# A change to a kernel

A Trainium2 kernel in Tile for eight cores. Each change is traced through the code before it is run; then its result is given, and at the end why.

## The inputs

From the reference program:

~~~python
D_MODEL = 1024
BATCH = 1
SEQ = 256
DEPTH = 2
CHUNK = 64
MEM_LEN = 256
D_MIX = D_MODEL
D_POOL = D_MIX // 4
D_SCONV = (D_MIX - D_POOL) // 2
D_CONF = D_MIX - D_POOL - D_SCONV
POOL_WINDOWS = (2, 4, 8, 16)
N_POOL_GROUPS = len(POOL_WINDOWS)
POOL_GROUP = D_POOL // N_POOL_GROUPS
SCONV_WIDTH = 3
CONF_WIDTH = 31
SPLITS = (D_POOL, D_POOL + D_SCONV, D_POOL + 2 * D_SCONV, D_POOL + 3 * D_SCONV,
          D_POOL + 3 * D_SCONV + D_CONF)
D_IN = D_POOL + 3 * D_SCONV + 2 * D_CONF
N_MEM_HEADS = 4
MEM_HEAD_DIM = D_MODEL // N_MEM_HEADS
D_FF = 2816
N_EXPERTS = 8
TOP_K = 2
D_FF_EXPERT = 3584
N_DENSE = (DEPTH + 1) // 2
N_MOE = DEPTH // 2
EPS = 1e-6
kernel_name = "hybrid_pool_sconv_conformer_moe_trunk"
_drawn_inputs = setup_float32
def setup_float32(seed: int = 0) -> dict:
    key = jax.random.key(0)
    ks = jax.random.split(key, 32)
    def nrm(k, shape, scale):
        return jax.random.normal(k, shape, dtype=jnp.float32) * scale
    def gain(k, shape):
        return 1.0 + 0.1 * jax.random.normal(k, shape, dtype=jnp.float32)
    L = DEPTH
    return {
        'x': nrm(ks[0], (BATCH, SEQ, D_MODEL), 1.0),
        'mem': nrm(ks[1], (BATCH, MEM_LEN, D_MODEL), 1.0),
        'mix_norm_g': gain(ks[2], (L, D_MODEL)),
        'w_in': nrm(ks[3], (L, D_MODEL, D_IN), D_MODEL ** -0.5),
        'pool_w': nrm(ks[4], (L, N_POOL_GROUPS, POOL_GROUP, POOL_GROUP), POOL_GROUP ** -0.5),
        'pool_scale': gain(ks[5], (L, D_POOL)),
        'sconv_w': nrm(ks[6], (L, SCONV_WIDTH, D_SCONV), SCONV_WIDTH ** -0.5),
        'conf_w': nrm(ks[7], (L, CONF_WIDTH, D_CONF), CONF_WIDTH ** -0.5),
        'conf_b': nrm(ks[8], (L, D_CONF), 0.02),
        'conf_ln_g': gain(ks[9], (L, D_CONF)),
        'conf_ln_b': nrm(ks[10], (L, D_CONF), 0.02),
        'group_norm_g': gain(ks[11], (L, D_MIX)),
        'w_out': nrm(ks[12], (L, D_MIX, D_MODEL), D_MIX ** -0.5),
        'mem_norm_g': gain(ks[13], (D_MODEL,)),
        'w_mem_kv': nrm(ks[14], (D_MODEL, 2 * D_MODEL), D_MODEL ** -0.5),
        'xattn_norm_g': gain(ks[15], (L, D_MODEL)),
        'w_q': nrm(ks[16], (L, D_MODEL, D_MODEL), D_MODEL ** -0.5),
        'w_o': nrm(ks[17], (L, D_MODEL, D_MODEL), D_MODEL ** -0.5),
        'ffn_norm_g': gain(ks[18], (L, D_MODEL)),
        'w_gu_dense': nrm(ks[19], (N_DENSE, D_MODEL, 2 * D_FF), D_MODEL ** -0.5),
        'w_down_dense': nrm(ks[20], (N_DENSE, D_FF, D_MODEL), D_FF ** -0.5),
        'w_router': nrm(ks[21], (N_MOE, D_MODEL, N_EXPERTS), D_MODEL ** -0.5),
        'w_gu_moe': nrm(ks[22], (N_MOE, N_EXPERTS, D_MODEL, 2 * D_FF_EXPERT), D_MODEL ** -0.5),
        'w_down_moe': nrm(ks[23], (N_MOE, N_EXPERTS, D_FF_EXPERT, D_MODEL), D_FF_EXPERT ** -0.5),
        'final_norm_g': gain(ks[24], (D_MODEL,)),
    }
def setup_float32(seed=0):
    import zlib
    import numpy as np
    out = dict(_drawn_inputs(seed))
    spreads = {}
    factors = {'xattn_norm_g': 2.779}
    for name, (base, spread) in spreads.items():
        noise = np.random.default_rng([zlib.crc32(name.encode()), seed]).standard_normal(out[name].shape)
        drawn = base * np.exp(spread * noise) if base else spread * noise
        out[name] = __import__('jax').numpy.asarray(drawn.astype(out[name].dtype))
    for name, factor in factors.items():
        out[name] = (out[name] * factor).astype(out[name].dtype)
    return out
def setup_inputs():
    return {k: jnp.asarray(v).astype(jnp.bfloat16) for k, v in setup_float32(0).items()}
~~~

## The kernel

This version passes the check below. Parts that the changes do not touch are left out, as marked.

~~~python
import contextlib
import numpy as np
import concourse.bass as bass
import concourse.tile as tile
from concourse import mybir
BF = mybir.dt.bfloat16
F32 = mybir.dt.float32
ACT = mybir.ActivationFunctionType
ALU = mybir.AluOpType
AX = mybir.AxisListType
G8 = [list(range(8))]
M8 = ("core_a", "core_b", "hbm")
EPS = 1e-6
D, T = 1024, 256
FF = 2816
FE = 3584
KB = 1024
WINDOW = 6
S_FEW, S_MANY = 88, 112
S_MORE = ((112, 128), (240, 16))
def input_shard_spec():
    return {
# ... lines 23 to 35 left out
NJ = 416
NCB = NJ + 128 + 128 + 256 + 2
def _consts_bf():
    ident = np.zeros((128, NJ), np.float32)
    ident[:, 160:288] = np.eye(128)
    tri = np.triu(np.ones((128, 128), np.float32), 1)
    ones = np.ones((128, 128), np.float32)
    iota = np.tile(np.arange(256, dtype=np.float32)[None, :], (128, 1))
    ind1 = np.zeros((128, 2), np.float32)
    ind1[64:96, 0] = 1.0
    ind1[0:48, 1] = 1.0
    return np.concatenate([ident, tri, ones, iota, ind1], axis=1)
def _pool_mats():
    m = np.zeros((4, 128, 2, 256), np.float32)
    for g, w in enumerate((2, 4, 8, 16)):
        a = np.zeros((256, 256), np.float32)
        for t in range(256):
            lo = max(0, t - w + 1)
            a[lo:t + 1, t] = 1.0 / min(t + 1, w)
            a[t, t] -= 1.0
        m[g] = a.reshape(2, 128, 256).transpose(1, 0, 2)
    return m
def kernel(tc, ins, outs):
# ... lines 59 to 63 left out
    ET = mybir.EngineType
    with tc.sbuf_pool(name="pp", bufs=1) as pp, tc.sbuf_pool(name="big", bufs=1) as big, \
            tc.psum_pool(name="ps", bufs=5) as psp, \
            tc.manual_schedule(engines={ET.PE, ET.Activation, ET.DVE}), contextlib.ExitStack() as stack:
        V, A, PE, P_ = nc.vector, nc.scalar, nc.tensor, nc.gpsimd
        tt, stt, ts = V.tensor_tensor, V.scalar_tensor_tensor, V.tensor_scalar
        act, mm = A.activation, PE.matmul
        def ps(shape, dt=F32, name="ps"):
            return psp.tile(shape, dt, name=name, tag="ps", bufs=5)
        def pl_(shape, dt=F32, name="pl"):
            return psp.tile(shape, dt, name=name, tag="lg", bufs=2)
        class Region:
            def __init__(self, base, size):
                self.base, self.size, self.cur = base, size, 0
            def reset(self, cur=0):
                self.cur = cur
            def __call__(self, shape, dt, name):
                n = int(np.prod(shape[1:])) * (4 if dt == F32 else 2)
                n = (n + 31) // 32 * 32
                assert self.cur + n <= self.size, (name, self.cur, n, self.size)
                t = big.tile(shape, dt, name=name, offset=self.base + self.cur)
                self.cur += n
                return t
        RA = Region(0, 80 * KB)
        RD = Region(112 * KB, 40 * KB)
        W = Region(152 * KB, 16 * KB)
        A.preload_act_table_set("natural_log_exp_and_others")
        CB = pp.tile([128, NCB - NJ], BF, name="CB")
        IDT = pp.tile([128, NJ], BF, name="IDT")
        CF = pp.tile([128, 2], F32, name="CF")
# ... lines 94 to 100 left out
        wmp = psp.tile([128, 512], F32, name="wmp", tag="wm", bufs=1)
        def warm(n, w=None):
            w = CB[:, 0:512] if w is None else w
            for _ in range(n):
                mm(wmp[:], w[:, 0:128], w, start=True, stop=True)
        bulk = []
        win = [WINDOW]
        def wrow(dst, src):
            i = nc.sync.dma_start(dst, src)
            if len(bulk) >= WINDOW + 8:
                tc.add_manual_dep(i.ins, bulk[-win[0]].ins.name,
                                  mybir.DependencyInfo(mybir.DependencyClass.Sync, mybir.DependencyReason.DATA),
                                  reason="bounds the bytes queued ahead of an exchange")
            bulk.append(i)
# ... lines 115 to 118 left out
        VR = RA([64, 128], BF, "VR")
        VA = RA([8, 128], BF, "VA")
        CW = RA([62, 384], BF, "CW")
        CFB = [R([1, 384], BF, f"CFB{l}") for l, R in ((0, RA), (1, RD))]
# ... lines 123 to 127 left out
        xalls = [pp.tile([128, 8, 288], BF, name=f"xall{i}") for i in range(2)]
        for t in xalls:
            V.memset(t[:, :, 0:32], 0.0)
        rx0 = pp.tile([128, 8, 256], BF, name="rx0")
        rx1 = pp.tile([128, 8, 256], BF, name="rx1")
        S8s = [pp.tile([128, 8, 2], F32, name=f"S8{i}") for i in range(2)]
        S16 = pp.tile([128, 8, 4], F32, name="S16")
        yc_all = pp.tile([128, 8, 96], BF, name="yc_all")
        cc = stack.enter_context(tc.collective(
            replica_groups=G8, sems=27,
            shared_outs=[xalls[0][:, :, 32:288], xalls[1][:, :, 32:288], rx0[:], rx1[:], S8s[0][:], S8s[1][:], S16[:], yc_all[:]]))
        sems = list(cc.sems)
        P_.dma_start(VA[:], ins["mix_norm_g"][0:1, :].rearrange("l (k p) -> (l k) p", p=128))
# ... lines 141 to 143 left out
        def vrow(key, ap, n, c0=0, w=128, eng=None, at=None):
            r = nrow[0] if at is None else at
            (eng or P_).dma_start(VR[r:r + n, c0:c0 + w], ap)
            if at is None:
                rows[key] = r
                nrow[0] += n
# ... lines 150 to 163 left out
        def load_wc(l, R):
            w = ins["w_in"][l, :, :].rearrange("(k p) c -> p k c", p=128)
            Wc[l] = []
            for k2 in range(4):
                t = R([128, 2, 768], BF, f"wc{l}{k2}")
                if l == 0:
                    wrow(t[:], w[:, 2 * k2:2 * k2 + 2, 1408:2176])
                else:
                    for i in range(2):
                        wrow(t[:, i, :], w[:, 2 * k2 + i, 1408:2176])
                Wc[l].append(t)
        def load_wab(l, R):
            w = ins["w_in"][l, :, :].rearrange("(k p) c -> p k c", p=128)
            Wab[l] = R([128, 8, 144], BF, f"wab{l}")
            for i, base in enumerate((256, 640, 1024)):
                wrow(Wab[l][:, :, 48 * i:48 * i + 48], w[:, :, bass.ds(sp_pid * 48 + base, 48)])
            Wp[l] = R([128, 8, 64], BF, f"wp{l}")
            wrow(Wp[l][:], w[:, :, bass.ds((sp_pid // 2) * 64, 64)])
            PW[l] = R([64, 32], BF, f"pw{l}")
            wrow(PW[l][:], ins["pool_w"][l, 0, :, :])
        def load_out(l, R):
            wo = ins["w_out"][l, :, :]
            Woc[l] = R([128, 3, 128], BF, f"woc{l}")
            wrow(Woc[l][:], wo[640:1024, :].rearrange("(k p) c -> p k c", p=128))
            Woab[l] = R([96, 8, 128], BF, f"woab{l}")
            wrow(Woab[l][0:48, :, :], wo[256:640, :].rearrange("(r p) c -> p r c", p=48))
            wrow(Woab[l][64:96, :, :], wo[0:256, :].rearrange("(r p) c -> p r c", p=32))
        def load_attn(l, R):
            Wq[l] = R([128, 8, 256], BF, f"wq{l}")
            for k in range(0, 8, 2):
                wrow(Wq[l][:, k:k + 2, :], ins["w_q"][l, k * 128:(k + 2) * 128, :].rearrange("(k p) c -> p k c", p=128))
            Wo[l] = R([128, 8, 128], BF, f"wo{l}")
            for k in range(0, 8, 4):
                wrow(Wo[l][:, k:k + 4, :].rearrange("p (h j) c -> p h (j c)", j=2),
                     ins["w_o"][l, k * 128:(k + 4) * 128, :].rearrange("(h p j) c -> p h (j c)", p=128, j=2))
# ... lines 199 to 211 left out
        PM = RD([128, 2, 256], BF, "PM")
# ... lines 213 to 239 left out
        wrt = pp.tile([128, 8, 8], BF, name="wrt")
        wr8 = pp.tile([128, D], BF, name="wr8", tag="y")[0:8, :]
        wrow(wr8, ins["w_router"][0, :, :].rearrange("(k p) e -> k (p e)", p=128))
        def router_weights():
            p = ps([128, 8, 8], BF)
            for e in range(8):
                PE.transpose(p[:, e, :], wr8.rearrange("k (p e) -> k p e", e=8)[:, :, e], IDT[0:8, 160:168])
            V.tensor_copy(wrt[:], p[:].rearrange("p e k -> p k e"))
        wgu = ins["w_gu_moe"][0, 0, :, :].rearrange("(k p) c -> p k c", p=128)
        wdn = ins["w_down_moe"][0, 0, :, :].rearrange("(k p) c -> p k c", p=128)
        GW, DW = {}, {}
        SLOT = {0: 5, 1: 6, 2: 0, 3: 1, 4: 2, 5: 3, 6: 4}
        def load_gu(j):
            t = big.tile([128, 2, 8, 512], BF, name=f"gw{j}", offset=SLOT[j] * 16 * KB)
            for b in range(2):
                for k in range(8):
                    wrow(t[:, b, k, :], wgu[:, k, b * FE + j * 512:b * FE + (j + 1) * 512])
            GW[j] = t
        def load_dn(j):
            t = big.tile([128, 4, D], BF, name=f"dw{j}", offset=(112 + 8 * j) * KB)
            for i in range(4):
                for h in range(2):
                    wrow(t[:, i, h * 512:(h + 1) * 512], wdn[:, 4 * j + i, h * 512:(h + 1) * 512])
            DW[j] = t
# ... lines 264 to 266 left out
        def rsqrt(dst, src, n):
            act(dst, src, ACT.Ln, bias=epsc[0:src.shape[0], :], scale=1.0 / n)
            act(dst, dst, ACT.Exp, scale=-0.5)
        def sigmoid_of(dst, src):
            act(dst, src, ACT.Exp, scale=-1.0)
            act(dst, dst, ACT.Ln, bias=1.0)
            act(dst, dst, ACT.Exp, scale=-1.0)
        def send(dst, src, pat, a2a=False):
            sem = sems.pop(0)
            inc = cc.remote_dma_broadcast_einops(dst, src, remote_sem=sem, **{"rearrange" if a2a else "repeat": pat})
            return sem, inc, dst
        def recv(*tokens):
            for sem, inc, dst in tokens:
                cc.wait_inc(sem, inc, acquire=[dst])
        def rms_stats(src, o):
            ss = pp.tile([128, 2], F32, name="ss", bufs=2)
            act(o[:, 0, :], src[:, 0, :], ACT.Square, accum_out=ss[:, 0:1])
            stt(o[:, 1, :], src[:, 1, :], 1.0, src[:, 1, :], ALU.mult, ALU.mult, accum_out=ss[:, 1:2])
            rr = pp.tile([128, 2], F32, name="rr", bufs=2)
            rsqrt(rr[:], ss[:], D)
            return rr
        def transpose_gain(src, dst_fn, gfn, k2, both=True):
            p = ps([128, 2, 256], BF)
            for kk in range(2):
                for n in range(2):
                    k = 2 * k2 + kk
                    PE.transpose(p[:, kk, n * 128:(n + 1) * 128], src[:, n, k * 128:(k + 1) * 128], ident)
            ts(dst_fn(2 * k2), p[:, 0, :], gfn(2 * k2), None, ALU.mult)
            if both:
                act(dst_fn(2 * k2 + 1), p[:, 1, :], ACT.Copy, scale=gfn(2 * k2 + 1))
            else:
                ts(dst_fn(2 * k2 + 1), p[:, 1, :], gfn(2 * k2 + 1), None, ALU.mult)
        VT = pp.tile([128, 64], F32, name="VT")
        def vec(key, i=0, n=1):
            return VT[:, rows[key] + i:rows[key] + i + n]
        warm(6, wz[:])
        rr0 = rms_stats(xt, xn)
        g0 = pp.tile([128, 8], F32, name="g0")
# ... lines 305 to 311 left out
        V.tensor_copy(cw[:], pc[:, :, 0:62])
        warm(4, wz[:])
        for n in range(2):
            ts(xn[:, n, :], xt[:, n, :], rr0[:, n:n + 1], None, ALU.mult)
        for k2 in range(4):
            transpose_gain(xn, lambda k: hpad[:, k, 32:288], lambda k: g0[:, k:k + 1], k2)
        cwx = [RA([128, 31, 3, 32], BF, "cwx0"), RD([128, 31, 3, 32], BF, "cwx1")]
        for ct in range(3):
            V.tensor_copy(cwx[0][:, :, ct, :], cw[:, ct, 0:31].unsqueeze(2).broadcast_to([128, 31, 32]))
        xres = pp.tile([128, T], F32, name="xres")
        xgp = pp.tile([128, T], F32, name="xgp")
        def late_small():
            p = ps([128, 64], BF)
            PE.transpose(p[:], VR[:], IDT[0:64, 160:224])
            V.tensor_copy(VT[:], p[:])
            p = ps([128, 256], BF)
            for n in range(2):
                PE.transpose(p[:, n * 128:(n + 1) * 128], xt[:, n, bass.ds(pe_col, 128)], ident)
            A.copy(xres[:], p[:])
        KT = RD([128, 2, 256], BF, "KT")
        Vm = RD([128, 2, 256], BF, "Vm")
        def mem_pieces():
            mn = big.tile([128, D], BF, name="mn", offset=0)
            mT = big.tile([128, 8, 256], BF, name="mT", offset=4 * KB)
            ms = pp.tile([128, 2], F32, name="ms")
            rm = pp.tile([128, 2], F32, name="rm")
            kp, vp = [None], [None]
            def stats(n):
                act(mn[:], memt[:, n, :], ACT.Square, accum_out=ms[:, n:n + 1])
                if n:
                    rsqrt(rm[:], ms[:], D)
            def tr(k2):
                transpose_gain(memt, lambda k: mT[:, k, :], lambda k: vec("memg", k), k2, False)
            def k_mm(j, k0=0, k1=8):
                if j == 0 and k0 == 0:
                    kp[0] = ps([128, 2, 256])
                for k in range(k0, k1):
                    mm(kp[0][:, j, :], wkv[:, k, j * 128:(j + 1) * 128], mT[:, k, :], start=(k == 0), stop=(k == 7))
            def k_out():
                p = ps([128, 256])
                row_of(p, hilo(rm[:], 2), 128)
                r = pp.tile([128, 256], F32, name="rmr", tag="me")
                A.copy(r[:], p[:])
                for j in range(2):
                    tt(KT[:, j, :], kp[0][:, j, :], r[:], ALU.mult)
            def v_mm(j):
                p = ps([128, 256])
                for k in range(8):
                    mm(p[:], mT[:, k, j * 128:(j + 1) * 128], wkv[:, k, 256:512], start=(k == 0), stop=(k == 7))
                act(Vm[:, j, :], p[:], ACT.Copy, scale=rm[:, j:j + 1])
            return stats, tr, k_mm, k_out, v_mm
        nx = [0]
        def prep_x(gv):
            ts(xgp[:], xres[:], gv, None, ALU.mult)
        def send_x(dp, gv, wn=7):
            xall, S8 = xalls[nx[0] % 2], S8s[nx[0] % 2]
            nx[0] += 1
            xg = pp.tile([128, T], BF, name="xg", tag="xg")
# ... lines 370 to 372 left out
            sq = pp.tile([128, 2, 256], BF, name="sq", tag="dgs")[:, 0, :]
            act(sq, xres[:], ACT.Square)
            warm(3)
            p = ps([128, 2])
            for n in range(2):
                mm(p[:, n:n + 1], sq[:, n * 128:(n + 1) * 128], ones[:, 0:1], start=True, stop=True)
            s1 = pp.tile([128, 2], F32, name="s1")
            V.tensor_copy(s1[:], p[:])
            recv(tx, send(S8[:], s1[:], "R p f -> S p R f"))
            warm(wn)
            return xall, S8
        def s_sum(S8):
            ss = pp.tile([128, 2], F32, name="ssum2", bufs=2)
            V.tensor_reduce(ss[:], S8[:].rearrange("p r n -> p n r"), AX.X, ALU.add)
            return ss
        def hilo(c, n):
            h = pp.tile([128, 2, 4], BF, name="hl", bufs=2)
            V.tensor_copy(h[:, 0, 0:n], c)
            tt(h[:, 1, 0:n], c, h[:, 0, 0:n], ALU.subtract)
            return h[:, :, 0:n]
        def row_of(p, h, M):
            n = h.shape[2]
            for v in range(2):
                for i in range(n):
                    mm(p[:, i * 128:(i + 1) * 128], h[:, v, i:i + 1].broadcast_to([128, M]), ident,
                       start=(v == 0 and i == 0), stop=(v == 1), skip_group_check=True)
        def r_tok(S8):
            rt = pp.tile([128, 2], F32, name="rt", bufs=2)
            rsqrt(rt[:], s_sum(S8)[:], D)
            return rt
        def mixer(l, h, S8, gnext, mem=None):
            wc, wab, wp, pw = Wc[l], Wab[l], Wp[l], PW[l]
            b3 = lambda a: a.unsqueeze(2).broadcast_to([128, 3, 32])
            zg = ps([128, 3, 64])
            za = ps([128, 3, 64])
            def zmm(z, base, k, ct, **kw):
                mm(z[:, ct, 0:62], wc[k // 2][:, k % 2, base + ct * 128:base + (ct + 1) * 128], h[:, k, bass.ds(pe_win, 62)], **kw)
# ... lines 410 to 420 left out
            def zsm(i, k0=0, k1=8):
                if k0 == 0:
                    zs[i] = ps([48, 256], name=f"zs{i}")
                for k in range(k0, k1):
                    mm(zs[i][:], wab[:, k, 48 * i:48 * i + 48], h[:, k, 32:288], start=(k == 0), stop=(k == 7))
# ... lines 426 to 429 left out
            gm = pp.tile([48, 2, 256], F32, name="gm", tag="me")
# ... lines 431 to 435 left out
            if l:
# ... lines 437 to 439 left out
                for v in range(2):
                    for n in range(2):
                        mm(rw[:], hl[:, v, n:n + 1].broadcast_to([128, 128]), IDT[:, bass.ds((pe_win1, pe_win)[n], 62)],
                           start=(v == 0 and n == 0), stop=(v == 1 and n == 1))
                rb = pl_([48, 256], name="rb")
                row_of(rb, hl, 48)
                zar = W([128, 3, 62], F32, "zar")
                A.copy(sg[:], zg[:, :, 0:62])
                A.copy(zar[:], za[:, :, 0:62])
                rwb = rw[:].unsqueeze(1).broadcast_to([128, 3, 62])
                rb1 = W([48, 256], F32, "rb1")
                rb2 = g2
                tt(sg[:], sg[:], rwb, ALU.mult)
                ts(sg[:], sg[:], -44.0, None, ALU.max)
                zsm(2)
                zsm(0)
                A.copy(rb1[:], rb[:])
                sigmoid_of(sg[:], sg[:])
                tt(zar[:], zar[:], rwb, ALU.mult)
# ... lines 459 to 461 left out
            else:
                ts(sg[:], zg[:, :, 0:62], -44.0, None, ALU.max)
                sigmoid_of(sg[:], sg[:])
                zsm(2)
                zsm(0)
                tt(hc[:], za[:, :, 0:62], sg[:], ALU.mult)
                A.copy(gc[:], zs[2][:])
            prod = W([128, 31, 3, 32], BF, "prod")
            cp = pl_([128, 3, 32], name="cp")
# ... lines 471 to 473 left out
            def taps(k0, k1):
                win = bass.AP(tensor=hc[:].tensor, offset=hc[:].offset + k0, ap=[hc[:].ap[0], [1, k1 - k0], [62, 3], [1, 32]])
                tt(prod[:, k0:k1, :, :], win, cwx[l][:, k0:k1, :, :], ALU.mult)
            def up_mm():
                for n in range(2):
                    for k in range(8):
                        mm(up[:, n, :], h[:, k, 32 + 128 * n:160 + 128 * n], wp[:, k, :], start=(k == 0), stop=(k == 7))
            def conv(k0, k1):
                if k0 == 0:
                    for ct in range(3):
                        mm(cp[:, ct, :], CFB[l][0:1, ct * 128:(ct + 1) * 128], ones[0:1, 0:32], start=(ct == 0), stop=False, skip_group_check=True)
                for k in range(k0, k1):
                    mm(cp[:], ident, prod[:, k, :, :], start=False, stop=(k == 30), skip_group_check=True)
            KS = ((0, 11), (11, 21), (21, 31))
# ... lines 488 to 498 left out
            else:
# ... lines 500 to 504 left out
                for k in KS:
                    conv(*k)
            ts(gc[:], vv[:, 0:256], w3[0], None, ALU.mult)
            stt(gc[:], vv[:, 1:257], w3[1], gc[:], ALU.mult, ALU.add)
            stt(gc[:], vv[:, 2:258], w3[2], gc[:], ALU.mult, ALU.add)
# ... lines 510 to 515 left out
            def pool_mm():
                for n in range(2):
                    mm(pl[:], ut[:, n, :], PM[:, n, :], start=(n == 0), stop=(n == 1))
# ... lines 519 to 522 left out
            if l:
                A.copy(plb[:], pl[:])
            else:
                zsm(1, 0, 3)
# ... lines 527 to 539 left out
            def colsum(i):
                for j in range(3):
                    for ct in range(3):
                        mm(vp[:, i, j, :], ones, cq[:, ct, :], start=(ct == 0), stop=(ct == 2))
# ... lines 544 to 548 left out
            def scale_yab():
                ts(yab[:], yraw[:], vec("gnab", l)[0:96, :], None, ALU.mult)
                return send(rx0[0:96, :, :], yab[:], "R p f -> S p R f")
            def norm_c():
                tt(cs[:], cs[:], rs_[:], ALU.mult)
                tt(cs[:], cs[:], b3(vec("lnb", 3 * l, 3)), ALU.add)
                ts(s2g[:], cs[:], -44.0, None, ALU.max)
            def group_stats():
                p = ps([128, 2, 2])
                for n in range(2):
                    mm(p[:, n, :], ysq[:, n * 128:(n + 1) * 128], ind1, start=True, stop=True)
                s2 = W([128, 2, 2], F32, "s2")
                for i, m in enumerate((256, 384)):
                    ts(s2[:, i, :], p[:, :, i], 1.0 / m, None, ALU.mult)
                return send(S16[:], s2[:].rearrange("p a b -> p (a b)"), "R p f -> S p R f")
            def scale_out():
                for ct in range(3):
                    ts(Woc[l][:, ct, :], Woc[l][:, ct, :], vec("gnc", 3 * l + ct), None, ALU.mult)
                prep_x(gnext)
            if l:
                warm(4)
                rsqrt(rs_[:], vp[:, 0, :, :], 384)
                tab = scale_yab()
# ... lines 572 to 574 left out
                tS = group_stats()
                warm(5)
                scale_out()
            else:
# ... lines 579 to 581 left out
                tt(z1, gc[:], zs[1][:], ALU.mult)
                A.copy(ut[:], up[:])
                norm_c()
                mem[1](0)
                pool_mm()
                A.copy(plb[:], pl[:])
                mem[1](1)
                mm(ya[64:96, :], pw[:], plb[:], start=True, stop=True)
                sigmoid_of(s2g[:], s2g[:])
                ts(yraw[64:96, :], ya[64:96, :], vec("psc", l)[64:96, :], None, ALU.mult)
                tab = scale_yab()
                mem[1](2)
                warm(2)
                act(ysq[:], yraw[:], ACT.Square)
            ycb = W([128, 3, 32], BF, "ycb")
            sab = W([128, 4], F32, "sab")
            pas = []
            def pa_mm(n0, n1):
                if n0 == 0:
                    pas.extend(ps([128, 256], name=f"pa{i}") for i in range(2))
                for n in range(n0, n1):
                    i, r = n // 8, n % 8
                    lo, hi = ((64, 96), (0, 48))[i]
                    mm(pas[i][:], Woab[l][lo:hi, r, :], rx0[lo:hi, r, :], start=(r == 0), stop=(r == 7))
            def sab_sum():
                V.tensor_reduce(sab[:], S16[:].rearrange("p r n -> p n r"), AX.X, ALU.add)
            def ln_of(t, n):
                act(t, t, ACT.Ln, bias=epsc[0:t.shape[0], :], scale=1.0 / n)
            def send_c():
                tt(ycb[:], cs[:], rs_[:], ALU.mult)
                return send(yc_all[:], ycb[:].rearrange("p a b -> p (a b)"), "R p f -> S p R f")
            if l:
                recv(tab)
            tt(cs[:], cs[:], s2g[:], ALU.mult)
            act(cq[:], cs[:], ACT.Square)
            if l:
                pa_mm(0, 5)
                colsum(1)
                act(rs_[:], vp[:, 1, :, :], ACT.Ln, bias=epsc, scale=1.0 / 384)
                recv(tS)
                sab_sum()
                ln_of(sab[:], 1)
                act(rs_[:], rs_[:], ACT.Exp, scale=-0.5)
                act(sab[:], sab[:], ACT.Exp, scale=-0.5)
                tyc = send_c()
                pa_mm(5, 14)
            else:
                tS = group_stats()
                mem[1](3)
                scale_out()
                colsum(1)
                mem[2](0)
                rsqrt(rs_[:], vp[:, 1, :, :], 384)
                mem[0](0)
                recv(tab)
                tyc = send_c()
                pa_mm(0, 8)
                recv(tS)
                sab_sum()
                rsqrt(sab[:], sab[:], 1)
                pa_mm(8, 13)
            hl = hilo(sab[:], 4)
            p2 = [ps([128, 256]) for _ in range(2)]
            for i in range(2):
                row_of(p2[i], hl[:, :, 2 * i:2 * i + 2], 128)
            pa_mm(14 if l else 13, 16)
            rab = pp.tile([128, 2, 256], F32, name="rab", tag="me")
            rbb = pp.tile([128, 2, 256], BF, name="rbb", tag="dgs")
            for i in range(2):
                A.copy(rab[:, i, :], p2[i][:])
                tt(rbb[:, i, :], pas[i][:], rab[:, i, :], ALU.mult)
            if mem:
                mem[0](1)
            recv(tyc)
            ycv = yc_all[:].rearrange("p r (c t) -> p r c t", c=3)
            dp = pl_([128, 256], name="dp")
            for ct in range(3):
                mm(dp[:].rearrange("p (r t) -> p r t", r=8), Woc[l][:, ct, :], ycv[:, :, ct, :], start=(ct == 0), stop=False, skip_group_check=True)
            for i in range(2):
                mm(dp[:], ident, rbb[:, i, :], start=False, stop=(i == 1), skip_group_check=True)
            return dp
        def attention(l, xall, S8, gnext, mid=None):
            qp = [ps([128, 128]) for _ in range(2)]
            qT = W([128, 2, 128], BF, "qT")
            for j in range(2):
                for k in range(8):
                    mm(qp[j][:], Wq[l][:, k, j * 128:(j + 1) * 128], xall[:, k, bass.ds(pe_half + 32, 128)], start=(k == 0), stop=(k == 7))
            V.tensor_copy(qT[:, 0, :], qp[0][:])
            A.copy(qT[:, 1, :], qp[1][:])
            rsc = W([128, 1], F32, "rsc")
            V.tensor_reduce(rsc[:], S8[:, :, bass.ds(dv_half, 1)].rearrange("p r n -> p n r"), AX.X, ALU.add)
            act(rsc[:], rsc[:], ACT.Ln, bias=epsc, scale=1.0 / D)
            act(rsc[:], rsc[:], ACT.Exp, scale=-0.5, bias=CF[:, 1:2])
            sp_ = ps([128, 256])
            for j in range(2):
                mm(sp_[:], qT[:, j, :], KT[:, j, :], start=(j == 0), stop=(j == 1))
            mx = W([128, 1], F32, "mx")
            V.tensor_reduce(mx[:], sp_[:], AX.X, ALU.max)
            nrsc = W([128, 1], F32, "nrsc")
            ts(nrsc[:], rsc[:], -1.0, None, ALU.mult)
            nb = W([128, 1], F32, "nb")
            tt(nb[:], mx[:], nrsc[:], ALU.mult)
            E = W([128, 256], BF, "E")
            ssum = W([128, 1], F32, "ssum")
            act(E[:], sp_[:], ACT.Exp, bias=nb[:], scale=rsc[:], accum_out=ssum[:])
            if mid:
                mid()
            else:
                warm(7)
            ri = W([128, 1], F32, "ri")
            V.reciprocal(ri[:], ssum[:])
            dgr = W([128, 128], BF, "dgr")
            ts(dgr[:], ident, ri[:], None, ALU.mult)
            pt = [ps([128, 128]) for _ in range(2)]
            pT = W([128, 2, 128], BF, "pT")
            for j in range(2):
                mm(pt[j][:], E[:, j * 128:(j + 1) * 128], dgr[:], start=True, stop=True)
            V.tensor_copy(pT[:, 0, :], pt[0][:])
            A.copy(pT[:, 1, :], pt[1][:])
            op = [ps([128, 128]) for _ in range(2)]
            for j in range(2):
                for m in range(2):
                    mm(op[j][:], Vm[:, m, :].rearrange("p (q j) -> p q j", j=2)[:, :, j], pT[:, m, :], start=(m == 0), stop=(m == 1))
            oT = W([128, 2, 128], BF, "oT")
            V.tensor_copy(oT[:, 0, :], op[0][:])
            A.copy(oT[:, 1, :], op[1][:])
            to = send(rx1[:], oT[:].rearrange("p a b -> p (a b)"), "R p f -> S p R f")
            prep_x(gnext)
            warm(10)
            recv(to)
            ov = rx1[:].rearrange("p (h n) (j t) -> p h n j t", n=2, j=2)
            dp = pl_([128, 256], name="dp")
            for hd in range(4):
                for j in range(2):
                    mm(dp[:].rearrange("p (n t) -> p n t", n=2), Wo[l][:, 2 * hd + j, :], ov[:, hd, :, j, :],
                       start=(hd == 0 and j == 0), stop=(hd == 3 and j == 1))
            return dp
        def reduce_scatter(trs, gnext, n=11):
            prep_x(gnext)
            warm(n)
            recv(trs)
            dp = pl_([128, 256], name="dp")
            for r in range(8):
                mm(dp[:], ident, rx0[:, r, :], start=(r == 0), stop=(r == 7))
            return dp
        def ffn_dense(xall, S8, gnext):
            actT = W([128, 3, 256], BF, "actT")
            rbb = W([128, 256], BF, "rbb16")
            g = W([128, 3, 256], F32, "g")
            gb = W([128, 3, 256], BF, "gb")
            e = W([128, 3, 256], F32, "e")
            eb = W([128, 3, 256], BF, "eb")
            PJ = (128, 128, 96)
            def zmm(b, j, z, k0=0, k1=8):
                for k in range(k0, k1):
                    mm(z[0:PJ[j], :], wgd[:, k, b * 352 + j * 128:b * 352 + j * 128 + PJ[j]], xall[:, k, 32:288], start=(k == 0), stop=(k == 7))
                return z
            zg = [zmm(0, 0, ps([128, 256])), ps([128, 256])]
            zmm(0, 1, zg[1], 0, 4)
            p = pl_([128, 256], name="rbp")
            rt = r_tok(S8)
            A.copy(g[:, 0, :], zg[0][:])
            row_of(p, hilo(rt[:], 2), 128)
            rb = pp.tile([128, 256], F32, name="rbf", tag="me")
            A.copy(rb[:], p[:])
            zmm(0, 1, zg[1], 4, 8)
            zg.append(zmm(0, 2, ps([128, 256])))
            zu = [zmm(1, j, ps([128, 256]) if j < 2 else pl_([128, 256], name="zu2")) for j in range(3)]
            def gate(j):
                M = PJ[j]
                if j == 0:
                    tt(g[:, 0, :], g[:, 0, :], p[:], ALU.mult)
                else:
                    tt(g[0:M, j, :], zg[j][0:M, :], rb[0:M, :], ALU.mult)
                ts(gb[0:M, j, :], g[0:M, j, :], -44.0, None, ALU.max)
                act(e[0:M, j, :], gb[0:M, j, :], ACT.Exp, scale=-1.0)
                act(e[0:M, j, :], e[0:M, j, :], ACT.Ln, bias=1.0)
                act(eb[0:M, j, :], e[0:M, j, :], ACT.Exp, scale=-1.0)
            def mult(j):
                M = PJ[j]
                tt(gb[0:M, j, :], gb[0:M, j, :], rbb[0:M, :], ALU.mult)
                tt(gb[0:M, j, :], gb[0:M, j, :], eb[0:M, j, :], ALU.mult)
                tt(actT[0:M, j, :], zu[j][0:M, :], gb[0:M, j, :], ALU.mult)
            gate(0)
            V.tensor_copy(rbb[:], rb[:])
            gate(1)
            gate(2)
            for j in range(3):
                mult(j)
            pt8 = W([128, 8, 256], BF, "pt8")
            pd = {}
            def down(m, js):
                if m not in pd:
                    pd[m] = ps([128, 256])
                for j in js:
                    mm(pd[m][:], wdd[0:PJ[j], j, m * 128:(m + 1) * 128], actT[0:PJ[j], j, :], start=(j == 0), stop=(j == 2))
            for m in range(4):
                down(m, (0, 1))
            for m in range(8):
                down(m, (2,) if m < 4 else (0, 1, 2))
                p = pd[m]
                if m % 2:
                    A.copy(pt8[:, m, :], p[:])
                else:
                    V.tensor_copy(pt8[:, m, :], p[:])
            return reduce_scatter(send(rx0[:], pt8[:], "R p S f -> S p R f", a2a=True), gnext)
        def moe(xall, S8):
            lp = ps([128, 2, 16])
            for n in range(2):
                for k in range(8):
                    mm(lp[:, n, 0:8], xall[:, k, 32 + n * 128:160 + n * 128], wrt[:, k, :], start=(k == 0), stop=(k == 7))
            lg = pp.tile([128, 2, 9], F32, name="lg")
            m8 = pp.tile([128, 2, 8], F32, name="m8")
            msk = W([128, 2], BF, "msk")
            mskf = pp.tile([128, 2], F32, name="mskf")
            msk8 = pp.tile([128, 2, 8], BF, name="msk8")
            V.tensor_copy(lg[:, :, 0:8], lp[:, :, 0:8])
            V.tensor_copy(lg[:, :, 8:9], lg[:, :, bass.ds(dv_pid, 1)])
            for n in range(2):
                V.max(m8[:, n, :], lg[:, n, 0:8])
            tt(msk[:], lg[:, :, 8], m8[:, :, 1], ALU.is_ge)
            tt(mskf[:], lg[:, :, 8], m8[:, :, 1], ALU.is_ge)
            for n in range(2):
                P_.tensor_scalar(msk8[:, n, :], lg[:, n, 0:8], m8[:, n, 1:2], None, ALU.is_ge)
            xtok = W([128, 2, D], BF, "xtok")
            rs = W([128, 128], F32, "rs_tok")
            S = S_MANY
            P = pp.tile([128, 2, 128], BF, name="P", tag="P")
            Pg = pp.tile([128, 2, 128], BF, name="Pg")
            pos = pp.tile([128, 2], F32, name="pos")
            rt = pp.tile([128, 2], F32, name="rt", bufs=2)
            tps = [[None, None], [None, None]]
            def tok(n, h):
                p = tps[n][h] = ps([128, 512], BF)
                for k in range(4):
                    PE.transpose(p[:, k * 128:(k + 1) * 128], xall[:, 4 * h + k, 32 + n * 128:160 + n * 128], ident)
            tok(0, 1)
            tok(0, 0)
            pp_ = pl_([128, 4])
            mm(pp_[:, 0:1], tri, msk[:, 0:1], start=True, stop=True)
            mm(pp_[:, 1:2], tri, msk[:, 1:2], start=True, stop=False)
            mm(pp_[:, 1:2], ones, msk[:, 0:1], start=False, stop=True)
            tok(1, 1)
            tok(1, 0)
            A.copy(xtok[:, 0, 512:], tps[0][1][:])
            V.tensor_copy(pos[:], pp_[:, 0:2])
            for n in range(2):
                ts(P[:, n, 0:S], iota[:, 0:S], pos[:, n:n + 1], mskf[:, n:n + 1], ALU.is_equal, ALU.mult)
            ss = s_sum(S8)
            A.copy(xtok[:, 1, 512:], tps[1][1][:])
            V.tensor_copy(xtok[:, 0, 0:512], tps[0][0][:])
            rsqrt(rt[:], ss[:], D)
            V.tensor_copy(xtok[:, 1, 0:512], tps[1][0][:])
            warm(2)
            hg = pp.tile([128, 8, 128], BF, name="hg")
            hp = {}
            def gather(h):
                p = hp[h] = ps([128, 4, S])
                for kk in range(4):
                    k = 4 * h + kk
                    for n in range(2):
                        mm(p[:, kk, :], xtok[:, n, k * 128:(k + 1) * 128], P[:, n, 0:S], start=(n == 0), stop=(n == 1))
            gather(1)
            cnt = pp.tile([1, 1], mybir.dt.int32, name="cnt")
            cp_ = pl_([1, 8])
            for n in range(2):
                mm(cp_[:], ones[:, 0:1], msk8[:, n, :], start=(n == 0), stop=(n == 1))
            cmx = pp.tile([1, 1], F32, name="cmx")
            hl = hilo(rt[:], 2)
            rp = pl_([128, S])
            for v in range(2):
                for n in range(2):
                    mm(rp[:], hl[:, v, n:n + 1].broadcast_to([128, 128]), P[:, n, 0:S], start=(v == 0 and n == 0), stop=(v == 1 and n == 1))
            gather(0)
            V.tensor_reduce(cmx[:], cp_[:], AX.X, ALU.max)
            V.tensor_copy(cnt[:], cmx[:])
            warm(3)
            A.copy(rs[:, 0:S], rp[:])
            for h in (1, 0):
                tt(hg[:, 4 * h:4 * h + 4, 0:S], hp[h][:], rs[:, 0:S].unsqueeze(1).broadcast_to([128, 4, S]), ALU.mult)
            load_dn(5)
            load_dn(6)
            ee = pp.tile([128, 2, 2], F32, name="ee")
            tt(ee[:, :, 0], m8[:, :, 1], m8[:, :, 0], ALU.subtract)
            tt(ee[:, :, 1], lg[:, :, 8], m8[:, :, 0], ALU.subtract)
            for n in range(2):
                act(ee[:, n, :], ee[:, n, :], ACT.Exp, scale=rt[:, n:n + 1])
            gate = pp.tile([128, 2], F32, name="gate")
            ts(gate[:], ee[:, :, 0], 1.0, None, ALU.add)
            V.reciprocal(gate[:], gate[:])
            tt(gate[:], gate[:], mskf[:], ALU.mult)
            tt(gate[:], gate[:], ee[:, :, 1], ALU.mult)
            for n in range(2):
                ts(Pg[:, n, 0:S], iota[:, 0:S], pos[:, n:n + 1], gate[:, n:n + 1], ALU.is_equal, ALU.mult)
            PgT = pp.tile([128, 2, 128], BF, name="PgT")
            acts = [pp.tile([128, 4, S_MANY], BF, name=f"act{j}") for j in range(7)]
            yT = hg
            y = pp.tile([128, D], BF, name="y", tag="y")
            pt8 = rx1
            def gate_up(hgt, S, mid=None):
                for j in range(7):
                    gp = ps([128, 4, S])
                    up = ps([128, 4, S])
                    for b, z in ((0, gp), (1, up)):
                        for i4 in range(4):
                            for k in (4, 5, 6, 7, 0, 1, 2, 3):
                                mm(z[:, i4, :], GW[j][:, b, k, i4 * 128:(i4 + 1) * 128], hgt[:, k, 0:S], start=(k == 4), stop=(k == 3))
                    g = pp.tile([128, 4, S_MANY], BF, name="mg", tag="mg")
                    ts(g[:, :, 0:S], gp[:], -44.0, None, ALU.max)
                    e = pp.tile([128, 4, 128], F32, name="me", tag="me")
                    sigmoid_of(e[:, :, 0:S], g[:, :, 0:S])
                    tt(g[:, :, 0:S], up[:], g[:, :, 0:S], ALU.mult)
                    tt(acts[j][:, :, 0:S], g[:, :, 0:S], e[:, :, 0:S], ALU.mult)
                    if j == 1 and mid:
                        mid()
            def gate_T(S):
                pgt = ps([128, 2, 128], BF)
                for n in range(2):
                    PE.transpose(pgt[0:S, n, :], Pg[:, n, 0:S], ident)
                A.copy(PgT[0:S, :, :], pgt[0:S, :, :])
            def combine(y, S, add, ms=range(8)):
                for m in ms:
                    p = ps([128, 256])
                    mm(p[:], y[0:S, m * 128:(m + 1) * 128], PgT[0:S, :, :].rearrange("s n t -> s (n t)"), start=True, stop=True)
                    if add:
                        tt(pt8[:, m, :], pt8[:, m, :], p[:], ALU.add)
                    elif m % 2:
                        A.copy(pt8[:, m, :], p[:])
                    else:
                        V.tensor_copy(pt8[:, m, :], p[:])
            def body(S):
                def to_tok(m0, m1):
                    yq = ps([128, 512], BF)
                    for m in range(m0, m1):
                        PE.transpose(yq[0:S, (m - m0) * 128:(m - m0 + 1) * 128], yT[:, m, 0:S], ident)
                    V.tensor_copy(y[0:S, m0 * 128:m1 * 128], yq[0:S, 0:(m1 - m0) * 128])
                gate_up(hg, S, lambda: gate_T(S))
                first = None
                yps = {}
                for m0, m1, f0, f1 in ((0, 4, 0, 24), (4, 6, 0, 24), (0, 4, 24, 28), (4, 6, 24, 28), (6, 8, 0, 28)):
                    if f0 == 0:
                        yps[m0] = pl_([128, 4, S], name="yp") if m0 == 0 else ps([128, 2, S], name="yp")
                    for f in range(f0, f1):
                        for m in range(m0, m1):
                            mm(yps[m0][:, m - m0, :], DW[f // 4][:, f % 4, m * 128:(m + 1) * 128], acts[f // 4][:, f % 4, 0:S], start=(f == 0 and m == m0), stop=(f == 27), skip_group_check=True)
                        if m0 == 6:
                            if f == 4:
                                to_tok(0, 4)
                            elif f == 11:
                                combine(y, S, False, range(4))
                            elif f == 15:
                                to_tok(4, 6)
                            elif f == 21:
                                combine(y, S, False, range(4, 6))
                    if f1 == 28:
                        done = (m0, m1)
                        V.tensor_copy(yT[:, m0:m1, 0:S], yps[m0][:])
                        if m0 == 0:
                            first = send(S16[:], m8[:, 0, 0:4], "R p f -> S p R f")
                to_tok(*done)
                combine(y, S, False, range(*done))
                return first
            def more():
                buf = yc_all[:].rearrange("p a b -> p (a b)")
                xk = buf[:, 0:256].rearrange("p (n d) -> p n d", n=2)
                aT = buf[:, 256:768].rearrange("p (i s) -> p i s", i=4)
                for s0, w in S_MORE:
                    for n in range(2):
                        ts(P[:, n, 0:w], iota[:, s0:s0 + w], pos[:, n:n + 1], mskf[:, n:n + 1], ALU.is_equal, ALU.mult)
                        ts(Pg[:, n, 0:w], iota[:, s0:s0 + w], pos[:, n:n + 1], gate[:, n:n + 1], ALU.is_equal, ALU.mult)
                    gate_T(w)
                    for k in range(8):
                        p = ps([128, 2, 128], BF)
                        for n in range(2):
                            PE.transpose(p[:, n, :], xall[:, k, 32 + n * 128:160 + n * 128], ident)
                        for n in range(2):
                            ts(xk[:, n, :], p[:, n, :], rt[:, n:n + 1], None, ALU.mult)
                        p = ps([128, 128])
                        for n in range(2):
                            mm(p[:, 0:w], xk[:, n, :], P[:, n, 0:w], start=(n == 0), stop=(n == 1))
                        V.tensor_copy(yT[:, k, 0:w], p[:, 0:w])
                    yp = [pl_([128, 512], name=f"yp{h}") for h in range(2)]
                    for j in range(7):
                        z = [ps([128, 512]) for _ in range(2)]
                        for b in range(2):
                            for k in range(8):
                                mm(z[b][0:w, :], yT[:, k, 0:w], GW[j][:, b, k, :], start=(k == 0), stop=(k == 7))
                        g = y[0:w, 0:512]
                        ts(g, z[0][0:w, :], -44.0, None, ALU.max)
                        e = pp.tile([128, 512], F32, name="me", tag="me")
                        sigmoid_of(e[0:w, :], g)
                        tt(g, z[1][0:w, :], g, ALU.mult)
                        tt(g, g, e[0:w, :], ALU.mult)
                        p = ps([128, 4, 128], BF)
                        for i in range(4):
                            PE.transpose(p[:, i, 0:w], y[0:w, i * 128:(i + 1) * 128], IDT[0:w, 160:160 + w])
                        V.tensor_copy(aT[:, :, 0:w], p[:, :, 0:w])
                        for i in range(4):
                            for h in range(2):
                                mm(yp[h][0:w, :], aT[:, i, 0:w], DW[j][:, i, h * 512:(h + 1) * 512],
                                   start=(j == 0 and i == 0), stop=(j == 6 and i == 3))
                    for h in range(2):
                        V.tensor_copy(y[0:w, h * 512:(h + 1) * 512], yp[h][0:w, :])
                    combine(y, w, True)
            n_tok = nc.values_load(cnt[0:1, 0:1], min_val=0, max_val=256)
            with tc.If(n_tok <= S_FEW, preferred_fallthrough_block=True) as few:
                finish(pt8, body(S_FEW))
            nx[0] -= 1
            with few.Else():
                first = body(S_MANY)
                with tc.If(n_tok > S_MANY):
                    more()
                finish(pt8, first)
        def finish(pt8, first):
            gv = vec("fing")
            dp = reduce_scatter(send(rx0[:], pt8[:], "R p S f -> S p R f", a2a=True), gv)
            recv(first)
            xall, S8 = send_x(dp[:], gv, 4)
            tps = []
            for n in range(2):
                p = [ps([128, 512], BF) for _ in range(2)]
                for k in (4, 5, 6, 7, 0, 1, 2, 3):
                    PE.transpose(p[k // 4][:, (k % 4) * 128:(k % 4 + 1) * 128], xall[:, k, 32 + n * 128:160 + n * 128], ident)
                tps.append(p)
            rt = pp.tile([128, 2], F32, name="rt", bufs=2)
            rsqrt(rt[:], s_sum(S8)[:], D)
            for n in range(2):
                ot = rx1[:, 4 * n:4 * n + 4, :].rearrange("p a b -> p (a b)")
                act(ot[:, 512:], tps[n][1][:], ACT.Copy, scale=rt[:, n:n + 1])
                ts(ot[:, 0:512], tps[n][0][:], rt[:, n:n + 1], None, ALU.mult)
                nc.sync.dma_start(out[0, n * 128:(n + 1) * 128, :], ot)
        mem = mem_pieces()
        dp = mixer(0, hpad, None, vec("xag", 0), mem)
        xall, S8 = send_x(dp[:], vec("xag", 0), 0)
        mem[2](1)
        mem[3]()
        for ct in range(3):
            P_.tensor_copy(cwx[1][:, :, ct, :], cw[:, ct, 31:62].unsqueeze(2).broadcast_to([128, 31, 32]))
        for j in (2, 3, 4):
            load_gu(j)
        W.reset()
        dp = attention(0, xall, S8, vec("ffg", 0), lambda: (mem[4](0), mem[4](1)))
        xall, S8 = send_x(dp[:], vec("ffg", 0))
        load_gu(5)
        W.reset()
        dp = ffn_dense(xall, S8, vec("mixg1"))
        load_gu(6)
        xall, S8 = send_x(dp[:], vec("mixg1"))
        W.reset()
        router_weights()
        dp = mixer(1, xall, S8, vec("xag", 1))
        xall, S8 = send_x(dp[:], vec("xag", 1))
        W.reset()
        dp = attention(1, xall, S8, vec("ffg", 1))
        for j in range(5):
            load_dn(j)
        xall, S8 = send_x(dp[:], vec("ffg", 1))
        W.reset()
        moe(xall, S8)
~~~

## The check

Each version is built for the chip and then run in the instruction-level simulator with its race detector on. The run must end, and the outputs must be finite and agree with the reference within bounds. A version can fail by a data race, a semaphore race, a deadlock, NaN or inf, wrong values, a read of memory that it has not written, or a refusal by the build. The simulator fills memory that was never written with NaN and refuses most reads of bytes that still belong to an earlier tile. Tile gives a tile its slot at its first write; tiles of one tag take their slots in the order in which the code first writes them, while other ready work may be reordered; a deadlock over slots is found when the kernel is built.

## Change 1, to the kernel above

~~~diff
--- before.py
+++ after.py
@@ -804,7 +804,7 @@
             for n in range(2):
                 P_.tensor_scalar(msk8[:, n, :], lg[:, n, 0:8], m8[:, n, 1:2], None, ALU.is_ge)
             xtok = W([128, 2, D], BF, "xtok")
-            rs = W([128, 128], F32, "rs_tok")
+            rs = yc_all[:].rearrange("p a b -> p (a b)")[:, 0:256].bitcast(F32)
             S = S_MANY
             P = pp.tile([128, 2, 128], BF, name="P", tag="P")
             Pg = pp.tile([128, 2, 128], BF, name="Pg")
@@ -847,18 +847,18 @@
             for n in range(2):
                 mm(cp_[:], ones[:, 0:1], msk8[:, n, :], start=(n == 0), stop=(n == 1))
             cmx = pp.tile([1, 1], F32, name="cmx")
+            V.tensor_reduce(cmx[:], cp_[:], AX.X, ALU.max)
+            V.tensor_copy(cnt[:], cmx[:])
+            V.tensor_copy(hg[:, 4:8, 0:S], hp[1][:])
+            gather(0)
+            A.copy(hg[:, 0:4, 0:S], hp[0][:])
             hl = hilo(rt[:], 2)
             rp = pl_([128, S])
             for v in range(2):
                 for n in range(2):
                     mm(rp[:], hl[:, v, n:n + 1].broadcast_to([128, 128]), P[:, n, 0:S], start=(v == 0 and n == 0), stop=(v == 1 and n == 1))
-            gather(0)
-            V.tensor_reduce(cmx[:], cp_[:], AX.X, ALU.max)
-            V.tensor_copy(cnt[:], cmx[:])
-            warm(3)
+            warm(1)
             A.copy(rs[:, 0:S], rp[:])
-            for h in (1, 0):
-                tt(hg[:, 4 * h:4 * h + 4, 0:S], hp[h][:], rs[:, 0:S].unsqueeze(1).broadcast_to([128, 4, S]), ALU.mult)
             load_dn(5)
             load_dn(6)
             ee = pp.tile([128, 2, 2], F32, name="ee")
@@ -887,10 +887,13 @@
                             for k in (4, 5, 6, 7, 0, 1, 2, 3):
                                 mm(z[:, i4, :], GW[j][:, b, k, i4 * 128:(i4 + 1) * 128], hgt[:, k, 0:S], start=(k == 4), stop=(k == 3))
                     g = pp.tile([128, 4, S_MANY], BF, name="mg", tag="mg")
-                    ts(g[:, :, 0:S], gp[:], -44.0, None, ALU.max)
+                    rb = rs[:, 0:S].unsqueeze(1).broadcast_to([128, 4, S])
+                    tt(g[:, :, 0:S], gp[:], rb, ALU.mult)
+                    ts(g[:, :, 0:S], g[:, :, 0:S], -44.0, None, ALU.max)
                     e = pp.tile([128, 4, 128], F32, name="me", tag="me")
                     sigmoid_of(e[:, :, 0:S], g[:, :, 0:S])
                     tt(g[:, :, 0:S], up[:], g[:, :, 0:S], ALU.mult)
+                    tt(e[:, :, 0:S], e[:, :, 0:S], rb, ALU.mult)
                     tt(acts[j][:, :, 0:S], g[:, :, 0:S], e[:, :, 0:S], ALU.mult)
                     if j == 1 and mid:
                         mid()
~~~

### Trace

1. The hunks, in order.
   - Hunk 1: `rs` stops being a `W` tile `[128,128]` F32. It becomes columns 0:256 of `yc_all` (bf16), bitcast to F32, 512 bytes per partition.
   - Hunk 2: the count reduction and `cnt` copy move up. `hp[1]` is copied unscaled to `hg[:, 4:8, 0:S]` on VectorE, then comes `gather(0)`, then a ScalarE copy to `hg[:, 0:4, 0:S]`. After that come `hilo`, `rp`, `warm(1)` in place of `warm(3)`, and the copy into `rs`. The two scaling `tt` go.
   - Hunk 3, in `gate_up`: `rb` is a broadcast view of `rs`. `gp` is multiplied by `rb` into `g`, `g` is clamped in place, and `e` is multiplied by `rb` in place before the last product.

2. Shape of the new `rs`. `yc_all` is `[128, 8, 96]` bf16; `p (a b)` gives 768 contiguous columns, and 0:256 bitcast to F32 is 128 columns. The write is `rs[:, 0:S]` with S = 112, which is 448 bytes. `body(S_FEW)` reads columns 0:88 and `body(S_MANY)` reads 0:112, so every column read was written. An offset of zero in a tile padded to 32 bytes or more meets the 4-byte element alignment which the Trainium skill's SBUF page requires.

3. Can a remote core still write `yc_all` when `rs` lands there? Remote writers come only from `send_c`: `send(yc_all[:], ycb[:]..., "R p f -> S p R f")`, once per mixer. The layer-1 mixer runs `recv(tyc)`, that is `cc.wait_inc(sem, inc, acquire=[dst])` with `yc_all` as `dst`, before its last matmuls. The wait covers the increments of the whole exchange, and later sends target `rx1`, `xalls`, `S8s`, `rx0` and `S16`. No remote write to `yc_all` is issued after layer 1's. The suspicion closes at `recv(tyc)`.

4. Local readers of the old `yc_all` bytes are the matmuls `mm(dp..., Woc[l][:, ct, :], ycv[:, :, ct, :] ...)`. The write `A.copy(rs[:, 0:S], rp[:])` goes through a view of the same tile, so the write-after-read dependency is tracked. In data terms too, `send_x` and the whole of `attention(1)` depend on `dp` and come between.

5. Does anything overwrite `rs` before its last read? `more()` takes `xk = buf[:, 0:256]`, exactly the same bytes, and writes `ts(xk[:, n, :], p[:, n, :], rt[:, n:n + 1], ...)`. But the Else branch calls `first = body(S_MANY)` first, and every `gate_up` read of `rb` lies in `body`. `more()` does not call `gate_up`; it normalises with `rt` itself. The readers of `rs` and the writers of `xk` are all VectorE instructions on the same tile, so the dependency is tracked. In the few branch, `finish` uses `rx0`, `rx1`, `S16`, `xall` and `S8`, not `yc_all`. Clean.

6. Why the move matters: `load_dn(5)` sits at (112 + 40) KiB = 152 KiB and `load_dn(6)` at 160 KiB, which is the whole of `W`. `gate_up` runs after those loads are issued. A `rs` left in `W` would share bytes with `load_dn(5)` while still needed. With `rs` outside, the remaining `W` tiles are `xtok` and `msk`. `xtok` is last read by `gather(0)` and `msk` by the `pp_` matmuls, both above the loads. No `W` tile is read afterwards.

7. PSUM slots for tag `ps` (5), counting from `lp` as slot 0: `tps` take 1, 2, 3 and 4 in the order (0,1), (0,0), (1,1), (1,0); `hp[1]` takes 0 and `hp[0]` takes 1. Slot 0 frees after the `lg` copy and slot 1 after `A.copy(xtok[:, 0, 512:], ...)`, both earlier in the text. `hp` is 4 × 112 × 4 = 1792 bytes, within one 2 KiB bank. For tag `lg` (2 slots) the order is `pp_`, `cp_`, `rp`. `rp` reuses `pp_`'s slot, released by the `pos` copy, above.

8. Can the new order deadlock?
   - VectorE: reduce `cp_`, copy `cnt`, copy `hp[1]`, `hilo`.
   - TensorE: `gather(1)`, `cp_`, `gather(0)`, `rp`, `warm(1)`.
   - ScalarE: `rsqrt(rt...)`, copy `hp[0]`, copy `rp`.

   VectorE's first waits need `cp_`, which needs `msk8` from GpSimd, which needs only `lg` and `m8`. `gather(0)` needs `xtok[:, :, 0:512]`, copied by VectorE earlier. `rp` needs `hl`, after TensorE items VectorE already awaited. ScalarE then follows. No cycle.

9. Is `hg` complete before use? Its halves 4:8 and 0:4 are written for 0:112 by two engines, and `gate_up` reads `hgt[:, k, 0:S]` for S of 88 or 112. `yT = hg` is overwritten only after the `gate_up` matmuls. Both copies read PSUM on VectorE or ScalarE, which is legal, and write bf16 to SBUF.

10. Arithmetic. Before, `hg = hp * rs` per slot. Both projections are linear per slot column, so `gp * rb` is the normalised gate: `gp` is `[128, 4, S]` with the slot last, and `rb` repeats over the four blocks. `e` is the sigmoid of the clamped `g`. The product is `(up * g) * (e * rb)`, which equals normalised up times `g` times the sigmoid, so `up` is scaled exactly once. An empty slot has `P` = 0, so `rp` = 0 and `hp` = 0: `g` = 0, `e` = 0.5, `e * rb` = 0, finite. The clamp at -44 still acts on the normalised value, so the exponential stays near e^44.

11. Rounding: `hg` is rounded to bf16 once as before, now unscaled, with the same relative error. `g` is bf16 as before. `up * g` is bf16 with a per-slot scale removed, so the relative error is alike and the range is ample. `e * rb` stays F32.

12. Neighbouring accesses in `gate_up` for j = 0, 3 and 6.
   - `tt(g, gp, rb)` has one PSUM input and one SBUF input, within the one-PSUM-input rule on the Trainium skill's PSUM page.
   - The in-place clamp follows on VectorE. The VectorE page says issue order alone does not make this read-after-write safe, but both name tile `g`, so Tile supplies the wait.
   - `tt(e, e, rb)` has two SBUF inputs, both starting at partition 0, so the quadrant hang condition does not hold. It waits on ScalarE's last `Exp` through tile `e`.
   - Tag `me` has one slot: j + 1's first ScalarE write waits for the final `tt` of j, earlier in VectorE's order.

13. The earlier `cnt` copy writes the same `[1,1]` tile from the same `cmx`, and `values_load` is later. Dropping two warm matmuls removes only writes to `wmp`, whose result none of the printed lines reads.

14. Weighing: no step left a fault. The riskiest new access is `rs` in the shared exchange buffer `yc_all`. Against remote writes it is closed by `recv(tyc)`, and against `more()` by the call order `body(S_MANY)` then `more()`. What remains is the builder's acceptance of the bitcast view, whose shape and alignment work out. The forecast is that the version passes.

Verdict before the run: it passes the check (chance of passing: 90 in 100).

### Result

The version passed the check.

## Why change 1 passed

A near version deadlocked:

~~~text
concourse.bass_interp.DeadlockException: Deadlock detected!
Tile sq_2631 (needed by I-2632, InstActivation from kernel.py::374) is waiting for a slot of tag 'dgs' of pool 'pp' (bufs=1); all of that tag's slots are held by rs_tok_1664.
If the tiles on a line above must be live at the same time, raise bufs= for their tag or give some of them another tag.
Core 0, ins I-2637, InstMatmult from kernel.py::378 deadlocked waiting for instruction I-2632, InstActivation from kernel.py::374 to complete in instruction I-2637
Core 0, ins I-2638, InstMatmult from kernel.py::378 deadlocked waiting for instruction I-2632, InstActivation from kernel.py::374 to complete in instruction I-2638
[cut]
~~~

From that version to this one:

~~~diff
--- before.py
+++ after.py
@@ -805,5 +805,5 @@
                 P_.tensor_scalar(msk8[:, n, :], lg[:, n, 0:8], m8[:, n, 1:2], None, ALU.is_ge)
             xtok = W([128, 2, D], BF, "xtok")
-            rs = pp.tile([128, 256], F32, name="rs_tok", tag="dgs")
+            rs = yc_all[:].rearrange("p a b -> p (a b)")[:, 0:256].bitcast(F32)
             S = S_MANY
             P = pp.tile([128, 2, 128], BF, name="P", tag="P")
~~~

The change lengthens the life of `rs`. It was consumed before the branch. Now `rb = rs[:, 0:S]...` reads it in `gate_up`, which `body(S_FEW)` calls in the first arm and `body(S_MANY)` in the `few.Else()` arm. Both arms end in `finish`, whose `send_x` creates `sq` with `tag="dgs"`.

The near version put `rs` in that tag. Its message says `sq_2631` waits for a `dgs` slot with `bufs=1`, held by `rs_tok_1664`, and that the blocked matmuls wait on the activation that writes `sq`.

Tile's rule is that a slot is released after all accessors of its tile. The likely pair is therefore the first arm's `sq` and `rs_tok`: the slot is requested before the last accessor in program order. The message names the two tiles and the tag, but not the arm.

The line `rs = yc_all[:].rearrange("p a b -> p (a b)")[:, 0:256].bitcast(F32)` takes no slot, and `yc_all` has its own. Its bytes are free: `recv(tyc)` makes later accesses to `yc_all` wait for the announced count, though it holds no engine itself. `more()` reuses those bytes only after `body(S_MANY)` has read them.

On a chip. No chip run of this version is shown, and a pass in the simulator leaves that open.

The trace in hindsight. The forecast was right. Steps 3 and 5 decided it: no printed remote write to `yc_all` follows layer 1's `send_c`, and `more()` follows the last read of `rs`. Steps 4 and 6 support them by ordering the earlier readers and keeping `rs` out of `W`.

One sentence of step 11 is inexact, without effect on the verdict: `hg` does not keep the same rounding error. `xtok` is bf16 and each column of `P` holds at most a single 1, so the unscaled `hp` is already a bf16 value and its copy into `hg` loses nothing. 

Steps 7 and 8 covered PSUM slots and engine order, but no step asked whether `rs` could hold a rotating SBUF slot across both arms, which is the near version's fault. Step 3's list of later sends includes `xalls`, whose send lies in left-out lines of `send_x`. The result settles the doubt in step 14 about the bitcast view, and the deadlock question for this build.

To carry over. When a change moves the read of a tile into an If, check whether its pool tag is requested again inside the If: with one slot, a tile written before the If and read inside it keeps the slot until the If ends.
